# A change to a kernel

A Trainium2 kernel in Tile. Each change is traced through the code before it is run; then its result is given, and at the end why.

## The inputs

From the reference program:

~~~python
D_MODEL = 1024
BATCH = 1
SEQ = 256
DEPTH = 1
CONV_DIM = 1024
CONV_WIDTH = 3
DIFF_HEADS = 8
DIFF_HEAD_DIM = 64
DIFF_V_DIM = 2 * DIFF_HEAD_DIM
Q_BLOCK = 128
N_BUCKETS = 32
MAX_DISTANCE = 128
MEM_LEN = 256
CROSS_HEADS = 4
CROSS_HEAD_DIM = D_MODEL // CROSS_HEADS
PEER_HEADS = 8
N_KEYS = 128
N_EXPERTS = N_KEYS * N_KEYS
PEER_TOPK = 16
PEER_DK = 256
PEER_DK_HALF = PEER_DK // 2
PEER_CHUNK = 128
IN_SPLITS = [CONV_DIM, CONV_DIM, CONV_DIM,
             DIFF_HEADS * 2 * DIFF_HEAD_DIM,
             DIFF_HEADS * 2 * DIFF_HEAD_DIM,
             DIFF_HEADS * DIFF_V_DIM,
             D_MODEL, D_MODEL]
IN_COLS = sum(IN_SPLITS)
DEPTH_2 = 2
N_A = DEPTH_2 // 2
N_B = DEPTH_2 - N_A
HEAD_DIM = 64
MIX_WIDTH = D_MODEL
MEM_HEADS = 4
MEM_WIDTH = MEM_HEADS * HEAD_DIM
MAIN_WIDTH = MIX_WIDTH - MEM_WIDTH
POOL_WINDOWS = (2, 4, 8, 16)
POOL_GROUPS = len(POOL_WINDOWS)
POOL_GROUP_DIM = MAIN_WIDTH // POOL_GROUPS
SWA_Q_HEADS = MAIN_WIDTH // HEAD_DIM
WINDOW = 128
def setup_inputs(seed=0):
    out = dict(first_inputs(seed))
    for name, value in second_inputs(seed + 1).items():
        if name != "x":
            out[name + "_2"] = value
    return out
def setup_inputs(seed=0):
    import zlib
    import numpy as np
    out = dict(_drawn_inputs(seed))
    spreads = {}
    factors = {'lambda_q1': 5.273,
     'lambda_k2': 8.0,
     'subln_g': 6.29,
     'norm_cross_g': 8.0,
     'norm_mem_g': 8.0,
     'norm_ffn_g': 8.0,
     'w_pq': 3.941,
     'sub_keys': 3.964,
     'peer_u': 4.354,
     'peer_v': 3.938,
     'norm_mix_2': 4.254,
     'pool_scale_2': 4.228,
     'kv_norm_2': 8.0,
     'k_norm_2': 8.0,
     'q_norm_2': 23.104,
     'mem_norm_2': 8.0,
     'mem_q_norm_2': 8.0,
     'mem_k_norm_2': 8.0,
     'sinks_2': 64.0,
     'norm_mlp_2': 5.459}
    for name, (base, spread) in spreads.items():
        noise = np.random.default_rng([zlib.crc32(name.encode()), seed]).standard_normal(out[name].shape)
        drawn = base * np.exp(spread * noise) if base else spread * noise
        out[name] = __import__('jax').numpy.asarray(drawn.astype(out[name].dtype))
    for name, factor in factors.items():
        out[name] = (out[name] * factor).astype(out[name].dtype)
    return out
~~~

## The kernel

This version passes the check below. Parts that the changes do not touch are left out, as marked.

~~~python
import math
from contextlib import ExitStack
import concourse.bass as bass
import concourse.tile as tile
from concourse import mybir
from concourse._compat import with_exitstack
F32 = mybir.dt.float32
F32R = mybir.dt.float32r
F16 = mybir.dt.float16
I32 = mybir.dt.int32
U32 = mybir.dt.uint32
AF = mybir.ActivationFunctionType
OP = mybir.AluOpType
AX = mybir.AxisListType
P = 128
T = 256
KC = 8
NEG = -1e30
OUT = (6, 7, 0, 1, 2, 3, 4, 5)
QSLOT = (0, 3, 1, 4, 2, 5, 6, 9, 7, 10, 8, 11)
EARLY, LATE = ((0, 1, 2, 3, 4, 5), (6, 7)), ((0, 1, 4, 5), (2, 3), (6, 7))
PARTS = ((0, 32), (32, 56), (56, 92), (92, 128))
N_FIRST = 64
GSCALE = 2.0 ** 15
_FIELDS = (
    ("g_mix", 8), ("one", 1), ("ident", 128), ("iota", 128), ("blk", 2),
    ("g_cross", 8), ("g_mem", 8), ("g_ffn", 8), ("g_final", 8),
    ("conv", 24), ("subln", 1), ("lamv", 256), ("pool_scale", 6), ("g_kv", 8),
    ("g_mix2", 16), ("g_memn2", 16), ("g_mlp2", 16), ("kn", 1), ("qn", 1), ("mqn", 2), ("mkn", 2),
    ("sinks", 12),
)
OFF = {}
_o = 0
for _n, _w in _FIELDS:
    OFF[_n] = (_o, _o + _w)
    _o += _w
N_SMALL, N_FAST = _o, 8
def plan(main, units, new_first=False):
    n = max([len(main)] + [a + len(b) for a, b in units])
    rank = lambda f: f.rank
    out = []
    for i in range(n):
        now = sorted(((i - a, b) for a, b in units if 0 <= i - a < len(b)), key=lambda t: t[0])
        mid = sorted((f for k, b in (now if new_first else now[::-1]) for f in b[k][0]), key=rank)
        if i < len(main):
            main[i].mid += mid
            out.append(main[i])
        else:
            out += mid
        out += sorted((f for k, b in now for f in b[k][1]), key=rank)
    return out
def within(main, items, first=0, last=None):
    last = len(main) if last is None else last
    k, n = 0, last - first
    for i in range(n):
        want = (len(items) * (i + 1)) // n
        main[first + i].mid += items[k:want]
        k = want
    return main
@with_exitstack
def tile_two_blocks(ctx: ExitStack, tc: tile.TileContext, d: dict, outT: bass.AP):
    nc = tc.nc
    ctx.enter_context(tc.manual_schedule())
    sb = ctx.enter_context(tc.tile_pool(name="sb", bufs=1))
    pp = ctx.enter_context(tc.tile_pool(name="pp", bufs=1, space=bass.MemoryType.PSUM))
    V, S, TE = nc.vector, nc.scalar, nc.tensor
    hook = d.get("hook")
    if hook: V, S, TE = hook.wrap(V, 'DVE'), hook.wrap(S, 'Activation'), hook.wrap(TE, 'PE')
    WB, LB, RB = 3, 2, 4
    late = []
    def lin_ps(shape):
        return pp.tile(shape, F32, name="lin_ps", tag="lin", bufs=2)
    def acc_ps():
        return pp.tile([P, 2, 512], F32, name="acc_ps", tag="acc", bufs=2)
    def misc_ps(shape):
        return pp.tile(shape, F32, name="misc_ps", tag="misc", bufs=2)
    def tmp(n, tag="tmp", bufs=3, dt=F32):
        return sb.tile([P, n], dt, name=tag, tag=tag, bufs=bufs)
    def mul(out, a, b):
        V.tensor_tensor(out, a, b, op=OP.mult)
    def add(out, a, b):
        V.tensor_tensor(out, a, b, op=OP.add)
    def sub(out, a, b):
        V.tensor_tensor(out, a, b, op=OP.subtract)
    def stt(out, a, s, b, op0, op1):
        V.scalar_tensor_tensor(out, a, s, b, op0=op0, op1=op1)
    def acopy(out, a, scale=1.0):
        S.activation(out, a, AF.Copy, scale=scale)
    small = sb.tile([P, N_SMALL], F32, name="small")
    x = sb.tile([P, KC, T], F32, name="x")
    nc.scalar.dma_start(small[:, :N_FAST], d["small"][:, :N_FAST])
    nc.scalar.dma_start(small[:, N_FAST:], d["small"][:, N_FAST:])
    def C(name, i=0, n=None):
        a, b = OFF[name]
        return small[:, a + i:(b if n is None else a + i + n)]
    ident = C("ident")
    one = C("one")
    hA = [sb.tile([P, KC, T], F32R, name=f"hA{i}") for i in range(2)]
    acc = sb.tile([P, T], F32, name="acc")
    rbc = sb.tile([P, T], F32, name="rbc")
    def part(i, dt=F32):
        a, b = PARTS[i]
        return sb.tile([P, (b - a) * T], dt, name=f"part{i}", tag=f"part{i}", bufs=1)
    class Arena:
        def __init__(self, t):
            self.t, self.o = t, 0
        def take(self, *shape):
            n = math.prod(shape)
            v = self.t[:, self.o:self.o + n]
            self.o += n
            if len(shape) == 1:
                return v
            names = " ".join(f"a{i}" for i in range(len(shape)))
            return v.rearrange(f"p ({names}) -> p {names}", **{f"a{i}": s for i, s in enumerate(shape)})
    class Step:
        def __init__(self, run, src=None):
            self.mid, self.hold, self.rank = [], 0, 0
            self.run, self.src, self.label = run, src, getattr(run, 'label', run.__qualname__.split('.<locals>.')[-2])
    def flush():
        while late:
            late.pop(0)()
    def middle(step):
        for s in step.mid:
            s.run()
        flush()
        if hook: hook.label = step.label
    def execute(steps, loads, opening):
        lin = [s for s in steps if s.src is not None]
        state = {"load": 0, "hi": 0, "lo": 0}
        def upto(what, f, n):
            while state[what] < min(len(lin), n):
                f(lin[state[what]])
                state[what] += 1
        def load(s):
            s.raw = sb.tile([P, 1024], F32, name="raw", tag="raw", bufs=RB)
            nc.sync.dma_start(s.raw, s.src)
        def high(s):
            s.hi = sb.tile([P, 1024], F32R, name="whi", tag="whi", bufs=WB)
            acopy(s.hi, s.raw)
        def low(s):
            s.lo = sb.tile([P, 1024], F32R, name="wlo", tag="wlo", bufs=LB)
            sub(s.lo, s.raw, s.hi)
        done = 0
        for n in range(RB):
            loads[n]()
            upto("load", load, n + 1)
        for n in range(WB):
            opening[n]()
            upto("hi", high, n + 1)
            flush()
            upto("lo", low, min(n + 1, LB))
        upto("load", load, LB + RB)
        for s in steps:
            if hook: hook.label = s.label
            if s.src is None:
                s.run()
                flush()
                continue
            def ahead(n):
                upto("hi", high, n + WB)
                upto("lo", low, n + LB)
                upto("load", load, n + LB + RB)
            done += 1
            s.ahead = lambda n=0: ahead(done + n)
            s.run(s.hi, s.lo)
            if not s.hold:
                s.ahead()
            flush()
    def fm(w, c, act, evac, order=EARLY):
        passes = []
        for n in range(len(order) + 1):
            passes += [(k, a, 0) for a in range(2) for ks in order[n:n + 1] for k in ks]
            passes += [(k, 0, 1) for ks in order[max(n - 1, 0):n] for k in ks]
        def run(hi, lo):
            ws = [v.rearrange("p (k n) -> p k n", k=KC) for v in (hi, lo)]
            ps = lin_ps([P, T])
            for n, (k, a, b) in enumerate(passes):
                TE.matmul(ps, ws[a][:, k], act[b][:, k], start=n == 0, stop=n == 3 * KC - 1)
            middle(step)
            evac(c, ps)
        run.label = 'fm:' + evac.__qualname__.split('.<locals>.')[-1 if 'lambda' not in evac.__qualname__ else -2] + str(c)
        step = Step(run, w[c])
        return step
    def tm(w, u, act, evac):
        st = {}
        def half(h):
            def run(hi, lo):
                wh = hi.rearrange("p (k n) -> p k n", k=4)
                wl = lo.rearrange("p (k n) -> p k n", k=4)
                if h == 0:
                    st["ps"] = lin_ps([P, 2, T])
                ps = st["ps"]
                for k in range(4):
                    for tt in range(2):
                        a0 = act[0][:, 4 * h + k, tt * P:(tt + 1) * P]
                        TE.matmul(ps[:, tt], a0, wh[:, k], start=h == 0 and k == 0 and tt == 0, stop=False,
                                  skip_group_check=True)
                        TE.matmul(ps[:, tt], a0, wl[:, k], start=False, stop=False, skip_group_check=True)
                for k in range(4):
                    for tt in range(2):
                        a1 = act[1][:, 4 * h + k, tt * P:(tt + 1) * P]
                        TE.matmul(ps[:, tt], a1, wh[:, k], start=False, stop=h == 1 and k == 3, skip_group_check=True)
                middle(out[h])
                if h == 1:
                    evac(u, ps)
            return run
        out = [Step(half(h), w[u, h]) for h in range(2)]
        return out
    def split(hi, lo, src):
        acopy(hi, src)
        late.append(lambda: sub(lo, src, hi))
    def gain_split(dst, c, src, g):
        acopy(dst[0][:, c], src, scale=g)
        late.append(lambda: stt(dst[1][:, c], src, g, dst[0][:, c], OP.mult, OP.subtract))
    def rsqrt(ms):
        n = ms.shape[1]
        y, t = tmp(n, "rs_y", 4), tmp(n, "rs_t", 2)
        V.tensor_scalar(y.bitcast(I32), ms.bitcast(I32), -0.5, 1597463007.0, op0=OP.mult, op1=OP.add)
        for _ in range(3):
            stt(t, y, -0.5, y, OP.mult, OP.mult)
            mul(t, t, ms)
            stt(y, t, 1.5, y, OP.add, OP.mult)
        return y
    def spread_tokens(out, col):
        for tt in range(2):
            TE.transpose(out[:, tt * P:(tt + 1) * P], col(tt), ident)
    def token_sums(key, sq, chunks=1):
        ps = AT["sum", key] = misc_ps([P, 2])
        for tt in range(2):
            for c in range(chunks):
                a = sq[:, c, tt * P:(tt + 1) * P] if chunks > 1 else sq[:, tt * P:(tt + 1) * P]
                TE.matmul(ps[:, tt:tt + 1], a, one, start=c == 0, stop=c == chunks - 1)
    def add_square(c, src):
        t = acc if c == 0 else tmp(T, "t1k", 4)
        S.activation(t, src, AF.Square)
        if c:
            late.append(lambda: add(acc, acc, t))
    def fold(sq, n):
        add(sq[:, :n], sq[:, :n], sq[:, n:2 * n])
    def token_scale(key, eps=1e-6):
        ms = tmp(2, "ms", 2)
        V.tensor_scalar(ms, AT.pop(("sum", key)), 1.0 / 1024, eps, op0=OP.mult, op1=OP.add)
        y = rsqrt(ms)
        R[key] = sb.tile([P, 2], F32, name="r_" + key)
        V.tensor_copy(R[key], y)
    def token_row(key, bc):
        ps = misc_ps([P, T])
        spread_tokens(ps, lambda tt: R[key][:, tt:tt + 1].to_broadcast([P, P]))
        acopy(bc, ps)
    def scaled(r, s, name):
        q = sb.tile([P, 2], F32, name=name)
        V.tensor_scalar(q, r, s, None, op0=OP.mult)
        return q
    steps = []
    R, AT = {}, {}
    def do(f, *a):
        def run():
            if hook: hook.label = f.__name__ + str([q for q in a if isinstance(q, (int, str))])
            f(*a)
        run.label = f.__name__
        return Step(run)
    def ranked(rank, f):
        f.rank = rank
        return f
    def scale_unit(key, sq, bc=None, also=(), chunks=1):
        last = [do(token_scale, key)] + list(also)
        return ([([], [do(token_sums, key, sq, chunks)]), (last, [])]
                + ([([], [do(token_row, key, bc)])] if bc is not None else []))
    def dump(name, f):
        if "dbg_" + name in d:
            steps.append(do(lambda: nc.sync.dma_start(d["dbg_" + name], f())))
    a0 = Arena(part(0, F32R))
    r1 = [a0.take(KC, T) for _ in range(2)]
    r2 = [a0.take(KC, T) for _ in range(2)]
    a1 = Arena(part(1))
    kF = a1.take(KC, T)
    bias = a1.take(8, T)
    o_at = a1.take(KC, T)
    a2 = Arena(part(2))
    qF = a2.take(KC, T)
    vT = a2.take(2, 1024)
    thc = a2.take(KC, T)
    tha = a2.take(KC, T)
    upad = [a2.take(2 + T) for _ in range(2)]
    r2bc = a2.take(T)
    a3 = Arena(part(3))
    memx = a3.take(KC, T)
    ckF = a3.take(KC, T)
    m1 = ckF
    sq_m = ckF.rearrange("p c t -> p (c t)")
    cvT = a3.take(2, 1024)
    e_bufs = [a3.take(2, T) for _ in range(2)]
    s_bufs = [a3.take(2, T) for _ in range(2)]
    aT_bufs = [a3.take(2, T) for _ in range(2)]
    sq_a = a3.t[:, a3.o - 2048:a3.o].rearrange("p (c t) -> p c t", c=KC)
    def load_x(c):
        nc.sync.dma_start(x[:, c:c + 2], d["xT"][:, c:c + 2])
    def start_norm(n):
        if n < 2:
            for c in range(4 * n, 4 * n + 4):
                gain_split(hA, c, x[:, c], C("g_mix", c, 1))
        else:
            for c in (0, 4):
                S.activation(sq_a[:, c:c + 4], x[:, c:c + 4], AF.Square)
    def start_scales():
        mul(r2bc, rbc, rbc)
        R["r8"] = scaled(R["mix"], 0.125, "r8")
        V.memset(upad[0][:, 0:2], 0.0)
        V.memset(upad[1][:, 0:2], 0.0)
        t = tmp(128)
        lv = C("lamv").rearrange("p (a b n) -> p a b n", a=2, b=2)
        mul(t.rearrange("p (a n) -> p a n", a=2), lv[:, :, 0], lv[:, :, 1])
        l2 = tmp(2, "lam2", 1)
        V.tensor_reduce(l2, t.rearrange("p (a n) -> p a n", a=2), axis=AX.X, op=OP.add)
        S.activation(l2, l2, AF.Exp)
        nl = sb.tile([P, 1], F32, name="nlam")
        sub(nl, l2[:, 1:2], l2[:, 0:1])
        V.tensor_scalar(nl, nl, -(0.8 - 0.6 * math.exp(0.0)), None, op0=OP.add)
        R["nlam"] = nl
        sg = sb.tile([P, 1], F32, name="subg")
        V.tensor_scalar(sg, C("subln"), 1.0 - (0.8 - 0.6 * math.exp(0.0)), None, op0=OP.mult)
        R["subg"] = sg
    def mem_chunk(c):
        gain_split(r2, c, memx[:, c], C("g_mem", c, 1))
    def mem_square(n):
        S.activation(sq_m[:, 1024 * n:1024 * (n + 1)], memx[:, 4 * n:4 * n + 4], AF.Square)
    def ev_v(dst, rname):
        def f(u, ps):
            for tt in range(2):
                acopy(dst[:, tt, u * T:(u + 1) * T], ps[:, tt], scale=R[rname][:, tt:tt + 1])
        return f
    def ev_copy(dst):
        return lambda c, ps: acopy(dst[:, c], ps)
    def ev_k(dst, bc):
        return lambda c, ps: mul(dst[:, c], ps, bc())
    def ev_cc(c, ps):
        R["tcc"] = tmp(T, "t1k", 4)
        mul(R["tcc"], ps, r2bc)
    def ev_cx(c, ps):
        u = upad[c % 2]
        mul(u[:, 2:], ps, R["tcc"])
        cv = tmp(T, "t1k", 4)
        acopy(cv, u[:, 2:], scale=C("conv", 16 + c, 1))
        stt(cv, u[:, 1:1 + T], C("conv", 8 + c, 1), cv, OP.mult, OP.add)
        stt(cv, u[:, 0:T], C("conv", c, 1), cv, OP.mult, OP.add)
        R["cv"] = cv
    def ev_cb(c, ps):
        y = tmp(T)
        mul(y, ps, R["cv"])
        split(r1[0][:, c], r1[1][:, c], y)
    def ev_gc(c, ps):
        t = tmp(T)
        mul(t, ps, rbc)
        S.activation(t, t, AF.Tanh, scale=0.5)
        stt(thc[:, c], t, 1.0, rbc, OP.add, OP.mult)
    def ev_ga(c, ps):
        t = tmp(T)
        mul(t, ps, rbc)
        S.activation(tha[:, c], t, AF.Tanh, scale=0.5)
    def at_logits(h):
        ps = AT["l"] = acc_ps()
        for qb, o in ((1, 0), (0, T)):
            nk = P * (qb + 1)
            for c in range(2):
                TE.matmul(ps[:, c, o:o + nk], qF[c * 64:(c + 1) * 64, h, qb * P:(qb + 1) * P],
                          kF[c * 64:(c + 1) * 64, h, :nk], start=True, stop=True)
    def at_exps(h):
        nb, sm = tmp(4, "nb", 4), tmp(4, "sm", 4)
        for qb, o in ((1, 0), (0, T)):
            nk, s = P * (qb + 1), s_bufs[qb]
            stt(s[:, :, :nk], AT["l"][:, :, o:o + nk], R["r8"][:, qb:qb + 1],
                bias[:, h:h + 1, T - nk:].to_broadcast([P, 2, nk]), OP.mult, OP.add)
            V.tensor_reduce(nb[:, 2 * qb:2 * qb + 2], s[:, :, :nk], axis=AX.X, op=OP.max, negate=True)
            for c in range(2):
                n = 2 * qb + c
                S.activation(e_bufs[qb][:, c, :nk], s[:, c, :nk], AF.Exp, bias=nb[:, n:n + 1],
                             accum_out=sm[:, n:n + 1])
        AT["sm"] = sm
    def at_probs(h):
        sm = AT["sm"]
        V.reciprocal(sm, sm)
        s2_ = sm.rearrange("p (b c) -> p b c", b=2)[:, :, 1]
        mul(s2_, s2_, R["nlam"].to_broadcast([P, 2]))
        for qb in (1, 0):
            nk, s, e = P * (qb + 1), s_bufs[qb], e_bufs[qb]
            V.tensor_scalar(e[:, 1, :nk], e[:, 1, :nk], sm[:, 2 * qb + 1:2 * qb + 2], None, op0=OP.mult)
            stt(s[:, 0, :nk], e[:, 0, :nk], sm[:, 2 * qb:2 * qb + 1], e[:, 1, :nk], OP.mult, OP.add)
    def at_transpose(h):
        ps = misc_ps([P, 2, T])
        for qb in range(2):
            for kb in range(qb + 1):
                TE.transpose(ps[:, kb, qb * P:(qb + 1) * P], s_bufs[qb][:, 0, kb * P:(kb + 1) * P], ident)
        aT = aT_bufs[h % 2]
        acopy(aT[:, 0], ps[:, 0])
        acopy(aT[:, 1, P:], ps[:, 1, P:])
    ms_at = sb.tile([P, 16], F32, name="ms_at")
    def at_out(h):
        aT = aT_bufs[h % 2]
        ps = AT["o"] = misc_ps([P, T])
        TE.matmul(ps, vT[:, 0, h * P:(h + 1) * P], aT[:, 0], start=True, stop=False, skip_group_check=True)
        TE.matmul(ps[:, P:], vT[:, 1, h * P:(h + 1) * P], aT[:, 1, P:], start=False, stop=True,
                  skip_group_check=True)
    def at_square(h):
        V.tensor_copy(o_at[:, h], AT["o"])
        AT["sq"] = tmp(T, "t1k", 4)
        S.activation(AT["sq"], AT["o"], AF.Square)
    def at_sums(h):
        ps = AT["ss"] = misc_ps([P, 2])
        for tt in range(2):
            TE.matmul(ps[:, tt:tt + 1], AT["sq"][:, tt * P:(tt + 1) * P], one, start=True, stop=True)
    def at_mean(h):
        V.tensor_scalar(ms_at[:, 2 * h:2 * h + 2], AT["ss"], 1.0 / 128, 1e-5, op0=OP.mult, op1=OP.add)
    def at_scale():
        AT["r"] = rsqrt(ms_at)
    def at_row(h):
        ps = AT["row"] = misc_ps([P, T])
        spread_tokens(ps, lambda tt: AT["r"][:, 2 * h + tt:2 * h + tt + 1].to_broadcast([P, P]))
    def at_norm(h):
        y = tmp(T)
        stt(y, AT["row"], R["subg"], o_at[:, h], OP.mult, OP.mult)
        split(r2[0][:, h], r2[1][:, h], y)
# ... lines 422 to 442 left out
    def ev_convout(c, ps):
        mul(m1[:, c], ps, thc[:, c])
    def ev_attnout(c, ps):
        t = tmp(T)
        stt(t, tha[:, c], 1.0, ps, OP.add, OP.mult)
        add(t, t, m1[:, c])
        split(r1[0][:, c], r1[1][:, c], t)
    def ev_mix(c, ps):
        stt(x[:, c], ps, 0.5, x[:, c], OP.mult, OP.add)
        gain_split(hA, c, x[:, c], C("g_cross", c, 1))
        add_square(c, x[:, c])
# ... lines 454 to 468 left out
    def cross_scales():
        R["rx16"] = scaled(R["cross"], 1.0 / 16, "r_cross16")
    def softmax_rows(ps, scales, nb_scale, e):
        nb, sm = tmp(2, "nb", 4), tmp(2, "sm", 4)
        V.tensor_reduce(nb, ps[:, :, :T], axis=AX.X, op=OP.max, negate=True)
        mul(nb, nb, nb_scale)
        for i in range(2):
            S.activation(e[:, i], ps[:, i, :T], AF.Exp, bias=nb[:, i:i + 1], scale=scales[i],
                         accum_out=sm[:, i:i + 1])
        return sm
    def divide_rows(e, sm):
        V.reciprocal(sm, sm)
        for i in range(2):
            V.tensor_scalar(e[:, i], e[:, i], sm[:, i:i + 1], None, op0=OP.mult)
    def cr_logits(h):
        ps = AT["l"] = acc_ps()
        for tt in range(2):
            for k in range(2):
                TE.matmul(ps[:, tt, :T], qF[:, 2 * h + k, tt * P:(tt + 1) * P], ckF[:, 2 * h + k],
                          start=k == 0, stop=k == 1)
    def cr_exps(h):
        AT["cr", h] = softmax_rows(AT["l"], [R["rx16"][:, tt:tt + 1] for tt in range(2)], R["rx16"], e_bufs[h % 2])
    def cr_probs(h):
        divide_rows(e_bufs[h % 2], AT["cr", h])
    def cr_turn(h):
        tr_pair(e_bufs[h % 2], aT_bufs[h % 2])
    def tr_pair(e, dst):
        ps = acc_ps()[:, 0].rearrange("p (m t) -> p m t", m=2)
        for tt in range(2):
            for m in range(2):
                TE.transpose(ps[:, m, tt * P:(tt + 1) * P], e[:, tt, m * P:(m + 1) * P], ident)
        acopy(dst, ps)
    def cr_out(h):
        for j in range(2):
            ps = AT["o", j] = misc_ps([P, T])
            for m in range(2):
                TE.matmul(ps, cvT[:, m, h * T + j * P:h * T + (j + 1) * P], aT_bufs[h % 2][:, m],
                          start=m == 0, stop=m == 1)
    def cr_split(h):
        for j in range(2):
            split(r1[0][:, 2 * h + j], r1[1][:, 2 * h + j], AT["o", j])
# ... lines 510 to 512 left out
    units = [(2, scale_unit("cross", acc, also=[do(cross_scales)]))]
    for h, (a, b) in enumerate(((4, 10), (8, 16), (14, 22), (19, 23))):
        units += [(a, [([], [do(cr_logits, h)]), ([do(cr_exps, h)], []), ([do(cr_probs, h)], []),
                       ([], [do(cr_turn, h)])]), (b, [([], [do(cr_out, h)]), ([do(cr_split, h)], [])])]
    steps += plan(main, units)
    def ev_co(c, ps):
        add(x[:, c], ps, x[:, c])
        gain_split(r2, c, x[:, c], C("g_ffn", c, 1))
        add_square(c, x[:, c])
# ... lines 522 to 540 left out
    iota4 = sb.tile([P, P, 4], F16, name="iota4")
    ij16 = rbc.bitcast(F16).rearrange("p (a t) -> p a t", a=2)
    g16 = acc.bitcast(F16).rearrange("p (a t) -> p a t", a=2)
    g_lo = sb.tile([P, T], F32, name="g_lo")
    top_i = tp_u = sh_u = None
    def peer_scales():
        nonlocal top_i, tp_u, sh_u
        u = tmp(2 * T, "two", 2, U32)
        top_i = u[:, 0:T].rearrange("p (c k) -> p c k", c=16)
        tp_u, sh_u = u[:, T:T + P].rearrange("p (h k) -> p h k", h=8), u[:, T + P:]
        nc.gpsimd.dma_start(keys, d["keysT"])
        V.tensor_copy(iota4, C("iota").unsqueeze(2).to_broadcast([P, P, 4]))
    def hf_chunk(c):
        t = tmp(T)
        stt(t, x[:, c], C("g_ffn", c, 1), rbc, OP.mult, OP.mult)
        split(hA[0][:, c], hA[1][:, c], t)
    def ev_pq(c, ps):
        acopy(qP[:, c], ps)
    def pq_scores(c):
        ps = misc_ps([P, 2, P])
        for tt in range(2):
            TE.matmul(ps[:, tt], qP[:, c, tt * P:(tt + 1) * P], keys[:, c], start=True, stop=True)
        for tt in range(2):
            acopy(sc[tt][:, c], ps[:, tt], scale=R["ffn"][:, tt:tt + 1])
# ... lines 565 to 573 left out
    def open_part(i):
        a, b = PARTS[i]
        st[i] = part(i).rearrange("p (i t) -> p i t", t=T)
    def where(c):
        for i, (a, b) in enumerate(PARTS):
            if a <= c < b:
                return st[i][:, c - a]
    def tk_keys(tt, c):
        v, i, s = top_v[:, c], top_i[:, c], sc[tt][:, c]
        V.max(v[:, 0:8], s)
        V.max_index(i[:, 0:8], v[:, 0:8], s)
        V.match_replace(s2, v[:, 0:8], s, -3e38)
        V.max(v[:, 8:16], s2)
        V.max_index(i[:, 8:16], v[:, 8:16], s2)
    def tk_cand(tt):
        v4 = top_v.rearrange("p (h c) k -> p h c k", c=2)
        v1, v2 = v4[:, :, 0], v4[:, :, 1]
        add(cand[:, :, 0:16], v2, v1[:, :, 0:1].to_broadcast([P, 8, 16]))
        for h in range(8):
            add(cand[:, h, 16:72].rearrange("p (a b) -> p a b", a=7),
                v1[:, h, 1:8].unsqueeze(2).to_broadcast([P, 7, 8]),
                v2[:, h, 0:8].unsqueeze(1).to_broadcast([P, 7, 8]))
        add(cand[:, :, 72:80], v1[:, :, 8:16], v2[:, :, 0:1].to_broadcast([P, 8, 8]))
    def tk_top(h):
        v, i, s = tv[:, h], tp_u[:, h], cand[:, h]
        V.max(v[:, 0:8], s)
        V.max_index(i[:, 0:8], v[:, 0:8], s)
        V.match_replace(s2[:, 0:80], v[:, 0:8], s, -3e38)
        V.max(v[:, 8:16], s2[:, 0:80])
        V.max_index(i[:, 8:16], v[:, 8:16], s2[:, 0:80])
    def tk_gates():
        e3 = ee.rearrange("p (h k) -> p h k", h=8)
        sub(e3, tv, tv[:, :, 0:1].to_broadcast([P, 8, 16]))
        S.activation(ee, ee, AF.Exp)
        sm = tmp(8, "gsum", 1)
        V.tensor_reduce(sm, e3, axis=AX.X, op=OP.add)
        V.reciprocal(sm, sm)
        mul(e3, e3, sm.unsqueeze(2).to_broadcast([P, 8, 16]))
# ... lines 612 to 626 left out
    def tk_tables(c):
        f4 = top_i.rearrange("p (h c) k -> p c k h", c=2)[:, c]
        V.tensor_copy(tab.rearrange("p (a h n) -> p a h n", a=16, h=8),
                      f4.unsqueeze(3).to_broadcast([P, 16, 8, 4]))
# ... lines 631 to 646 left out
    def tk_floats():
        for n in range(2):
            V.tensor_copy(fl[n], d16[:, n])
    def tk_turn():
        AT["tk"] = ps = misc_ps([P, 3, P])
        for n, src in enumerate((fl[0], fl[1], ee)):
            TE.transpose(ps[:, n], src, ident)
    def tk_turned(tt):
        cols, ps = slice(tt * P, (tt + 1) * P), AT["tk"]
        acopy(ij16[:, :, cols], ps[:, 0:2])
        acopy(g16[:, 0, cols], ps[:, 2], scale=GSCALE)
        stt(g_lo[:, cols], ps[:, 2], GSCALE, g16[:, 0, cols], OP.mult, OP.subtract)
    def topk(tt, first, last):
        items = [(10, do(tk_keys, tt, c)) for c in range(16)] + [(10, do(tk_cand, tt))]
        items += [(8, do(tk_top, h)) for h in range(8)] + [(6, do(tk_gates)), (9, do(tk_decode))]
        items += [(w, do(tk_gather, c, s)) for c in range(2) for s, w in enumerate((15, 11, 24))] + [(2, do(tk_floats))]
        total, at, by = sum(w for w, _ in items), 0, [[] for _ in range(last - first)]
        for w, f in items:
            at += w
            by[(at * (last - first) - 1) // total].append(f)
        return [(first, [(b, []) for b in by]), (last, [([], [do(tk_turn)]), ([do(tk_turned, tt)], [])])]
    prog = {"chunks": 0, "tokens": 0}
    GW = {}
    def ev_u(c, ps):
        t0, a = prog["tokens"], where(c)
        if t0 < T:
            S.activation(a[:, t0:], ps[:, t0:], AF.Gelu)
        if t0:
            g = tmp(T)
            S.activation(g[:, :t0], ps[:, :t0], AF.Gelu)
            stt(a[:, :t0], a[:, :t0], 1.0 / GSCALE, g[:, :t0], OP.mult, OP.mult)
        prog["chunks"] = c + 1
    def gate_hot(q):
        ts_ = slice(4 * q, 4 * q + 4)
        hot = []
        for a in range(2):
            h = tmp(T, "t1k", 4).bitcast(F16).rearrange("p (i n) -> p i n", n=4)
            V.tensor_tensor(h, iota4, ij16[:, a, ts_].unsqueeze(1).to_broadcast([P, P, 4]), op=OP.is_equal)
            hot.append(h)
        gj = tmp(1024, "two", 2, F16).rearrange("p (a i n) -> p a i n", a=2, n=4)
        mul(gj[:, 0], hot[1], g16[:, 0, ts_].unsqueeze(1).to_broadcast([P, P, 4]))
        GW[q] = hot, gj
    def gate_low(q):
        hot, gj = GW[q]
        for n in range(4):
            acopy(gj[:, 1, :, n], hot[1][:, :, n], scale=g_lo[:, 4 * q + n:4 * q + n + 1])
    def gate_sum(q):
        if q % 2 == 0:
            GW["ps"] = acc_ps().rearrange("p a (b i) -> p (a b) i", i=P)
        (i_hot, _), gj = GW.pop(q)
        for n in range(4):
            o = GW["ps"][:, 4 * (q % 2) + n]
            for a in range(2):
                TE.matmul(o, gj[:, a, :, n], i_hot[:, :, n], start=a == 0, stop=a == 1, skip_group_check=True)
    def gate_store(q):
        n, t0 = prog["chunks"], 8 * (q // 2)
        w = GW["ps"].rearrange("p t i -> p i t")
        for i, (a, b) in enumerate(PARTS):
            m = min(max(n, a), b)
            if m > a:
                o = st[i][:, 0:m - a, t0:t0 + 8]
                stt(o, w[:, a:m], 1.0 / GSCALE, o, OP.mult, OP.mult)
            if m < b:
                acopy(st[i][:, m - a:b - a, t0:t0 + 8], w[:, m:b])
        prog["tokens"] = t0 + 8
# ... lines 712 to 731 left out
    def wa_split(c):
        w = tmp(2 * T, "two", 2, F32R)
        wa[c] = w[:, :T], w[:, T:]
        split(wa[c][0], wa[c][1], where(c))
# ... lines 736 to 753 left out
    B = {}
    def open_b():
# ... lines 756 to 766 left out
        B["gains"] = g = sb.tile([P, KC + 3], F32, name="gains")
# ... lines 768 to 770 left out
        B["gf2"] = g2 = sb.tile([P, KC, 2], F32, name="gf2")
        V.memset(g2, 1.0)
        mul(g2[:, :, 1], C("g_final"), C("g_final"))
        B["nsink"] = sb.tile([P, 12], F32, name="nsink")
# ... lines 775 to 794 left out
    def mem2_chunk(c):
        S.activation(B["sqm"][:, c * T:(c + 1) * T], B["mem"][:, c], AF.Square)
        for l in range(2):
            gain_split(B["p0"] if l == 0 else B["p1"], c, B["mem"][:, c], C("g_memn2", 8 * l + c, 1))
    def head_sums(key, vals):
        n = len(vals)
        ps = AT["hs", key] = AT["free"].rearrange("p (t n) -> p t n", t=2) if key == "qc" else misc_ps([P, 2, 2 * n])
        for c in range(n):
            for tt in range(2):
                TE.matmul(ps[:, tt, 2 * c:2 * c + 2], AT["sq", key][c][:, tt * P:(tt + 1) * P], C("blk"),
                          start=True, stop=True, skip_group_check=True)
    def head_squares(key, vals):
        AT["sq", key] = [tmp(T, "t1k", 4) for _ in vals]
        for c, v in enumerate(vals):
            S.activation(AT["sq", key][c], v(), AF.Square)
    def head_scales(key, rkey, n):
        rcol, a = R[rkey], AT["hs", key]
        r2 = tmp(2, "hs_r2", 2)
        stt(r2, rcol, 1.0 / 64, rcol, OP.mult, OP.mult)
        ms = tmp(16, "hs_ms", 2)[:, :2 * n]
        m3 = ms.rearrange("p (t n) -> p t n", t=2)
        for tt in range(2):
            V.tensor_scalar(m3[:, tt], a[:, tt], r2[:, tt:tt + 1], 1e-6, op0=OP.mult, op1=OP.add)
        y = rsqrt(ms)
        R["h", key] = r = sb.tile([P, 2, n], F32, name="rh_" + key)
        mul(r, y.rearrange("p (t n) -> p t n", t=2), rcol.unsqueeze(2).to_broadcast([P, 2, n]))
    def head_unit(key, rkey, vals, pause=0):
        first, sums = do(head_squares, key, vals), do(head_sums, key, vals)
        return (([([first], []), ([], [sums])] if pause else [([first], [sums])])
                + [([do(head_scales, key, rkey, 2 * len(vals))], [])])
# ... lines 825 to 827 left out
        def wide():
            AT["wide"] = []
            for c in range(2):
                w = tmp(2 * P, "tmp").rearrange("p (t h n) -> p t h n", t=2, h=2)
                V.tensor_copy(w, R["h", key][:, :, first + 2 * c:first + 2 * c + 2].unsqueeze(3).to_broadcast([P, 2, 2, 64]))
                AT["wide"].append(w)
        def rows():
            ps = AT["rows"] = misc_ps([P, 2, T])
            for c in range(2):
                spread_tokens(ps[:, c], lambda tt: AT["wide"][c][:, tt].rearrange("p h n -> p (h n)"))
        def fin():
            for c in range(2):
                stt(vals[c](), vals[c](), B["gains"][:, gain:gain + 1], AT["rows"][:, c], OP.mult, OP.mult)
        head, (scales, _) = head_unit(key, rkey, list(others) + vals)
        return [head, (scales + [do(wide)], []), ([], [do(rows)]), ([do(fin)], [])]
    def ev_to(name, *sub_):
        def f(c, ps):
            a = B[name]
            for i in sub_:
                a = a[i]
            acopy(a[:, c], ps)
        return f
    def ev_tokens(name, l, rkey):
        def f(u, ps):
            a = B[name] if l is None else B[name][l]
            for tt in range(2):
                acopy(a[:, tt], ps[:, tt], scale=R[rkey][:, tt:tt + 1])
        return f
    def later(name):
        return LateB(B, name)
# ... lines 858 to 867 left out
    def ot_evac(tt):
        V.tensor_copy(B["ot"][:, tt, :512], wa["ps"][tt][:, 0])
        acopy(B["ot"][:, tt, 512:], wa["ps"][tt][:, 1])
    def ot_turn():
        AT["ot"] = [acc_ps() for _ in range(2)]
        for c in range(KC):
            ps = AT["ot"][c // 4][:, (c % 4) // 2, (c % 2) * T:(c % 2 + 1) * T]
            for tt in range(2):
                TE.transpose(ps[:, tt * P:(tt + 1) * P], B["ot"][:, tt, c * P:(c + 1) * P], ident)
    def ot_add(n):
        add(x[:, 2 * n:2 * n + 2], AT["ot"][n // 2][:, n % 2].rearrange("p (c t) -> p c t", c=2), x[:, 2 * n:2 * n + 2])
    def ot_split(c):
        gain_split(hA, c, x[:, c], B["gains"][:, c:c + 1])
    def ot_square(n):
        S.activation(B["sq"][:, 4 * n:4 * n + 4], x[:, 4 * n:4 * n + 4], AF.Square)
    def ot_sums():
        ps = AT["ots"] = misc_ps([P, 2, 2])
        for tt in range(2):
            for c in range(KC):
                TE.matmul(ps[:, tt], B["sq"][:, c, tt * P:(tt + 1) * P], B["gf2"][:, c], start=c == 0, stop=c == KC - 1,
                          skip_group_check=True)
    def ot_scales():
        m, r = tmp(4, "ot_m", 1), tmp(2, "ot_r", 1)
        s1, s2_ = AT["ots"][:, :, 0], AT["ots"][:, :, 1]
        V.tensor_scalar(m[:, 0:2], s1, 1.0 / 1024, 1e-6, op0=OP.mult, op1=OP.add)
        V.reciprocal(r, m[:, 0:2])
        mul(r, r, s2_)
        V.tensor_scalar(m[:, 2:4], r, 1.0 / 1024, 1e-6, op0=OP.mult, op1=OP.add)
        y = rsqrt(m)
        for key in ("final", "mix2_0"):
            R[key] = sb.tile([P, 2], F32, name="r_" + key)
        V.tensor_copy(R["final"], y[:, 0:2])
        mul(R["mix2_0"], y[:, 0:2], y[:, 2:4])
    def final_chunk(c):
        stt(x[:, c], x[:, c], C("g_final", c, 1), acc, OP.mult, OP.mult)
    def me_logits(l, c):
        ps = AT["ml", c] = acc_ps()
        for i in range(2):
            o = i * 64
            for tt in range(2):
                TE.matmul(ps[:, i, tt * T:(tt + 1) * T], B["qm"][o:o + 64, c, tt * P:(tt + 1) * P],
                          B["mk"][l][o:o + 64, c], start=tt == 0, stop=tt == 1, skip_group_check=True)
    def me_exps(key, c):
        ps = AT["ml", c].rearrange("p i (t m) -> p (i t) m", t=2)
        r = R["h", key][:, :, 2 * c:2 * c + 2]
        nb, sm = tmp(4, "nb", 4), tmp(4, "sm", 4)
        V.tensor_reduce(nb, ps, axis=AX.X, op=OP.max, negate=True)
        mul(nb.rearrange("p (i t) -> p t i", i=2), nb.rearrange("p (i t) -> p t i", i=2), r)
        for i in range(2):
            for tt in range(2):
                n = 2 * i + tt
                S.activation(B["me"][c][:, n], ps[:, n], AF.Exp, bias=nb[:, n:n + 1], scale=r[:, tt, i:i + 1],
                             accum_out=sm[:, n:n + 1])
        AT["me", c] = sm
    def me_probs(c):
        sm, e = AT["me", c], B["me"][c]
        V.reciprocal(sm, sm)
        for n in range(4):
            V.tensor_scalar(e[:, n], e[:, n], sm[:, n:n + 1], None, op0=OP.mult)
    def me_turn(c):
        ps = acc_ps()
        for i in range(2):
            for tt in range(2):
                for m in range(2):
                    o = m * T + tt * P
                    TE.transpose(ps[:, i, o:o + P], B["me"][c][:, 2 * i + tt, m * P:(m + 1) * P], ident)
        acopy(B["mT"][c].rearrange("p (i m) t -> p i (m t)", i=2), ps)
    def me_out(l, c):
        ps = AT["mo", c] = misc_ps([P, T])
        for i in range(2):
            h = 2 * c + i
            for m in range(2):
                TE.matmul(ps[i * 64:(i + 1) * 64], B["mv"][l][:, m, h * 64:(h + 1) * 64], B["mT"][c][:, 2 * i + m],
                          start=m == 0, stop=m == 1, skip_group_check=True)
    def me_split(c):
        split(B["p0"][0][:, 6 + c], B["p0"][1][:, 6 + c], AT["mo", c])
    def mem_att(l, c, key):
        return [([], [do(me_logits, l, c)]), ([do(me_exps, key, c)], []), ([do(me_probs, c)], []),
                ([], [do(me_turn, c)]), ([], [do(me_out, l, c)]), ([do(me_split, c)], [])]
    GRP = ((0, 0), (0, 1), (1, 1), (2, 2), (2, 3), (3, 3))
    def ev_main(u, ps):
        for tt in range(2):
            acopy(B["uT"][:, tt, u * T:(u + 1) * T], ps[:, tt], scale=R["mix2_0"][:, tt:tt + 1])
    def pool_means(u):
        ps = misc_ps([P, 2, T])
        for j in range(2):
            c = 2 * u + j
            g0, g1 = GRP[c]
            for g, lo, hi in ((g0, 0, P),) if g0 == g1 else ((g0, 0, 64), (g1, 64, P)):
                f = slice(c * P + lo, c * P + hi)
                TE.matmul(ps[lo:hi, j], B["uT"][:, 0, f], B["pm"][:, g, 0:T], start=True, stop=False,
                          skip_group_check=True)
                TE.matmul(ps[lo:hi, j, P:], B["uT"][:, 1, f], B["pm"][:, g, T:], start=False, stop=True,
                          skip_group_check=True)
        acopy(B["q"][:, 2 * u:2 * u + 2], ps)
    def pool_mix(pair):
        AT["po"] = acc_ps()
        for oc in range(3):
            kcs = ((0, 1), (0, 1, 2), (1, 2))[oc]
            first = 7 * pair + (0, 2, 5)[oc]
            ps = AT["po"][:, oc // 2, (oc % 2) * T:(oc % 2 + 1) * T]
            for n, k in enumerate(kcs):
                TE.matmul(ps, B["pw"][:, first + n], B["q"][:, 3 * pair + k], start=n == 0 and oc != 1,
                          stop=n == len(kcs) - 1, skip_group_check=True)
    def pool_split(pair):
        for oc in range(3):
            c, ps = 3 * pair + oc, AT["po"][:, oc // 2, (oc % 2) * T:(oc % 2 + 1) * T]
            gain_split(B["p0"], c, ps, C("pool_scale", c, 1))
    def pool_unit(pair):
        return [([], [do(pool_mix, pair)]), ([do(pool_split, pair)], [])]
    def ev_out(c, ps):
        add(x[:, c], ps, x[:, c])
        gain_split(hA, c, x[:, c], C("g_mlp2", c, 1))
        add_square(c, x[:, c])
    def panels(w, act, last_evac):
        n, st_ = w.shape[0], {}
        def part_(k, o, hi, lo):
            h = act(k)
            ps = st_["ps"][o // 4][:, (o % 4) // 2, (o % 2) * T:(o % 2 + 1) * T]
            c = slice(o * P, (o + 1) * P)
            TE.matmul(ps, hi[:, c], h[0], start=k == 0 and o % 2 == 0, stop=False, skip_group_check=True)
            TE.matmul(ps, hi[:, c], h[1], start=False, stop=False, skip_group_check=True)
            TE.matmul(ps, lo[:, c], h[0], start=False, stop=k == n - 1, skip_group_check=True)
        def evac(o, m):
            ps = st_["ps"][o // 4][:, (o % 4) // 2].rearrange("p (c t) -> p c t", c=2)[:, o % 2:o % 2 + m]
            add(x[:, o:o + m], ps, x[:, o:o + m])
            flush()
            last_evac(o, m)
# ... lines 996 to 1009 left out
                    def parts(k, *os_):
                        for o in os_:
                            part_(k, o, *((hi, lo) if k == n - 1 else st_["w"]))
# ... lines 1013 to 1031 left out
        def ev_up(c, ps):
            if c < LAG - 1:
                acopy(B["q"][:, c], ps)
            else:
                up_split(c, ps)
        def up_split(c, a):
            t, q = tmp(T), tmp(T)
            stt(t, a, 0.0, rbc, OP.max, OP.mult)
            h = hid[c] = [B["p1"][i][:, c % KC] for i in range(2)]
            S.activation(h[0], t, AF.Square)
            mul(q, t, t)
            late.append(lambda: sub(h[1], q, h[0]))
        def up_late(c):
            up_split(c, B["q"][:, c])
            flush()
# ... lines 1047 to 1055 left out
    LAG = 5
# ... lines 1057 to 1075 left out
    def ev_down0(o, n):
        for c in range(o, o + n):
            gain_split(hA, c, x[:, c], C("g_mix2", 8 + c, 1))
# ... lines 1079 to 1084 left out
    def kv_split(c):
        gain_split(B["p1"], c, x[:, c], C("g_kv", c, 1))
    def sw_logits(c):
        if c < 3:
            ps = acc_ps()
            AT["sl", c] = [ps[:, i] for i in range(2)]
        else:
            AT["sl", c] = [AT.pop("spare") if (c, i) == (3, 0) else misc_ps([P, 3 * P]) for i in range(2)]
        for i in range(2):
            o = i * 64
            for qb, at in ((1, 0), (0, T)):
                nk = P * (qb + 1)
                TE.matmul(AT["sl", c][i][:, at:at + nk], B["q"][o:o + 64, c, qb * P:(qb + 1) * P], B["k"][o:o + 64, c // 3, :nk],
                          start=qb == 1, stop=qb == 0, skip_group_check=True)
    def sw_exps(c, key, n):
# ... lines 1100 to 1103 left out
        for qb, at in ((1, 0), (0, T)):
# ... lines 1105 to 1108 left out
            V.tensor_reduce(nb[:, 2 * qb:2 * qb + 2], s[:, :, :nk], axis=AX.X, op=OP.max, negate=True)
        V.tensor_tensor(n2, n2, nsink, op=OP.min)
        add(e2, sink, n2)
        for qb, at in ((1, 0), (0, T)):
# ... lines 1113 to 1118 left out
    def sw_probs(c):
        sm, es = AT["sw", c]
        add(sm, sm, es)
        V.reciprocal(sm, sm)
        for qb, at in ((1, 0), (0, T)):
            nk, s = P * (qb + 1), B["s"][c % 4][:, :, at:at + P * (qb + 1)]
            for i in range(2):
                r = sm[:, 2 * qb + i:2 * qb + i + 1]
                V.tensor_scalar(s[:, i, :nk], s[:, i, :nk], r, None, op0=OP.mult)
    def sw_turn(c):
        for i in range(2):
            ps = lin_ps([P, 2, T])
            for qb in range(2):
                for kb in range(qb + 1):
                    o = kb * P + (0 if qb else T)
                    TE.transpose(ps[:, kb, qb * P:(qb + 1) * P], B["s"][c % 4][:, i, o:o + P], ident)
            acopy(B["aT"][c % 4][i][:, 0], ps[:, 0])
            acopy(B["aT"][c % 4][i][:, 1, P:], ps[:, 1, P:])
    def sw_out(c):
        ps = AT["so", c] = lin_ps([P, T])
        for i in range(2):
            kv = QSLOT[2 * c + i] // 3
            o = ps[i * 64:(i + 1) * 64]
            TE.matmul(o, B["v"][:, 0, kv * 64:(kv + 1) * 64], B["aT"][c % 4][i][:, 0], start=True, stop=False,
                      skip_group_check=True)
            TE.matmul(o[:, P:], B["v"][:, 1, kv * 64:(kv + 1) * 64], B["aT"][c % 4][i][:, 1, P:], start=False,
                      stop=True, skip_group_check=True)
    def sw_split(c):
        split(B["p0"][0][:, c], B["p0"][1][:, c], AT["so", c])
    def swa(c, key, n):
        turn = [([do(sw_probs, c)], []), ([], [do(sw_turn, c)])] if c < 3 else [([do(sw_probs, c)], [do(sw_turn, c)])]
        return [([], [do(sw_logits, c)]), ([do(sw_exps, c, key, n)], [])] + turn + [
                ([], [do(sw_out, c)]), ([do(sw_split, c)], [])]
    def spare():
        AT["spare"] = ps = misc_ps([P, 512])
        AT["free"] = ps[:, 3 * P:3 * P + 12]
    qs = [lambda c=c: B["q"][:, c] for c in range(6)]
    def x_square(n):
        S.activation(B["sq"][:, 4 * n:4 * n + 4], x[:, 4 * n:4 * n + 4], AF.Square)
# ... lines 1158 to 1163 left out
    at = ((8, "qb", 0),) + at[1:]
    units += [(n, swa(c, *key)) for c, (n, *key) in enumerate(at)]
    def ev_out1(o, n):
        for c in range(o, o + n):
            gain_split(hA, c, x[:, c], C("g_mlp2", 8 + c, 1))
# ... lines 1169 to 1172 left out
    def ev_down1(o, n):
        nc.sync.dma_start(outT[o:o + n].rearrange("c p t -> p c t"), x[:, o:o + n])
    steps += mlp(1, ev_down1)
    execute(steps, [lambda c=c: load_x(c) for c in range(0, KC, 2)], [lambda n=n: start_norm(n) for n in range(WB)])
class LateB:
    def __init__(self, B, name, get=None):
        self.get = get or (lambda: B[name])
    def __getitem__(self, i):
        return self.get()[i]
def _layout(inputs):
    import numpy as np
    def c(a):
        return np.ascontiguousarray(np.asarray(a), dtype=None)
    def fm(w):
        n = w.shape[1] // P
        return c(w.reshape(KC, P, n, P).transpose(2, 1, 0, 3).reshape(n, P, 1024))
    def tmw(w):
        u = w.shape[1] // T
        return c(w.reshape(2, 4, P, u, T).transpose(3, 0, 2, 1, 4).reshape(u, 2, P, 1024))
    def tok(a):
        return c(np.asarray(a).reshape(T, KC, P).transpose(2, 1, 0))
# ... lines 1194 to 1196 left out
    w = i["w_in"][0]
    for n, name in enumerate(("cb", "cc", "cx", "q", "k", "v", "gc", "ga")):
        part = w[:, n * 1024:(n + 1) * 1024]
        out["w_" + name] = tmw(part) if name == "v" else fm(part)
# ... lines 1201 to 1222 left out
    for g in range(4):
        for t in range(T):
            n = min(t + 1, 2 << g)
            pm[g, t + 1 - n:t + 1, t] = f32(1) / f32(n)
            pm[g, t, t] -= f32(1)
# ... lines 1228 to 1252 left out
    def put(name, a):
        lo, hi = OFF[name]
        s[:, lo:hi] = a
    def cols(g):
        return np.asarray(g).reshape(-1, P).T
# ... lines 1258 to 1275 left out
def kernel(**inputs):
# ... lines 1277 to 1282 left out
    for name, a in lay.items():
        arrays[f"in_{name}_dram"] = a
        aps[name] = nc.dram_tensor(f"in_{name}_dram", a.shape, mybir.dt.from_np(a.dtype), kind="ExternalInput").ap()
    out = nc.dram_tensor("out_0_dram", (KC, P, T), F32, kind="ExternalOutput").ap()
# ... lines 1287 to 1292 left out
~~~

## The check

Each version is built for the chip and then run in the instruction-level simulator with its race detector on. The run must end, and the outputs must be finite and agree with the reference within bounds. A version can fail by a data race, a semaphore race, a deadlock, NaN or inf, wrong values, a read of memory that it has not written, or a refusal by the build. The simulator fills memory that was never written with NaN and refuses most reads of bytes that still belong to an earlier tile. Tile gives a tile its slot at its first write; tiles of one tag take their slots in the order in which the code first writes them, while other ready work may be reordered; a deadlock over slots is found when the kernel is built.

## Change 1, to the kernel above

~~~diff
--- before.py
+++ after.py
@@ -66,7 +66,7 @@
     V, S, TE = nc.vector, nc.scalar, nc.tensor
     hook = d.get("hook")
     if hook: V, S, TE = hook.wrap(V, 'DVE'), hook.wrap(S, 'Activation'), hook.wrap(TE, 'PE')
-    WB, LB, RB = 3, 2, 4
+    WB, LB, RB = 3, 3, 3
     late = []
     def lin_ps(shape):
         return pp.tile(shape, F32, name="lin_ps", tag="lin", bufs=2)
@@ -141,9 +141,9 @@
             s.lo = sb.tile([P, 1024], F32R, name="wlo", tag="wlo", bufs=LB)
             sub(s.lo, s.raw, s.hi)
         done = 0
-        for n in range(RB):
-            loads[n]()
-            upto("load", load, n + 1)
+        for n, f in enumerate(loads):
+            f()
+            upto("load", load, min(n + 1, RB))
         for n in range(WB):
             opening[n]()
             upto("hi", high, n + 1)
~~~

### Trace

1. Hunk 1 sets `WB, LB, RB` from 3, 2, 4 to 3, 3, 3: tag "wlo" gets 3 slots instead of 2, tag "raw" 3 instead of 4, and `ahead` and the prologue use the new numbers. Hunk 2 runs over every entry of `loads` instead of `range(RB)`, and caps the weight loads at `min(n + 1, RB)`. PSUM tags, shapes and engine operands are untouched.

2. Is any `load_x` lost? `loads` is built from `range(0, KC, 2)`, giving c = 0, 2, 4, 6, so four entries. With RB = 3 the old loop would have dropped c = 6. The new loop runs all four, so x is fully written. The weight loads go 1, 2, 3, 3, so raw 0, 1 and 2 take the three slots and no fourth is requested early.

3. Space: a "raw" tile is [P, 1024] F32, 4096 bytes per partition. A "wlo" tile is [P, 1024] F32R, also 4096 bytes. One slot is removed and one added, so the two tags still hold 6 × 4096 = 24576 bytes.

4. Prologue, n = 0, 1, 2. `opening[n]()` is `start_norm(n)`; `opening` has WB = 3 entries, unchanged. Then `upto("hi", high, n + 1)` makes hi n from raw n, `flush()` follows, and `upto("lo", low, min(n + 1, LB))` makes lo n. At n = 2 the cap is now 3, so lo 2 is created here; it reads raw 2 and hi 2, both written just before. After the loop hi 0..2 and lo 0..2 exist, each in a fresh slot.

5. `upto("load", load, LB + RB)` still means 6. Raw 3, 4, 5 are requested with three slots, evicting raw 0, 1, 2. Is a reader of those emitted later? Their readers are `acopy(s.hi, s.raw)` and `sub(s.lo, s.raw, s.hi)`, and both have been emitted for 0..2 by step 4. The loads therefore wait only on earlier instructions.

6. First step, done = 1: the matmuls of step 0 read hi 0 and lo 0 before `s.ahead()`. Then hi reaches 4 (index 3, evicting hi 0), lo reaches 4 (index 3, evicting lo 0), load reaches 7 (index 6, evicting raw 3). Raw 3 had its high and low emitted in this same call, ahead of the load.

7. Middle trip, done = 20: hi index 22 evicts 19, lo index 22 evicts 19, raw index 25 evicts 22. Index 19 is the step just run, and raw 22 has just been read by high and low. At the end each `upto` stops at `len(lin)`, so nothing is requested past the list.

8. Does `low` ever precede `high` of the same step, now that the margins are equal? In `ahead`, `upto("hi", high, n + WB)` precedes `upto("lo", low, n + LB)` with WB = LB = 3, so `s.hi` exists by then. The Vector `sub` waits on the Scalar copy, which waits on its raw DMA and on PE releasing hi; all of these are earlier in the code.

9. Held steps: `panel`, `panels` and `v_step` are partly left out and may call `s.ahead(n)` with another argument. In general the newest lo index is done + n + LB - 1, so its victim is done + n - 1 whatever LB is. The hi victim is the same index as before, since WB did not change. Raw's victim is done + n + LB - 1, precisely the last index whose low was emitted in that call. So a held weight tile is evicted at the same point as with two wlo slots; `st_["w"]` gains no new conflict.

10. Could SP block in a cycle? Load 6 now waits for `low` of index 3, which waits for wlo slot 0, hence the matmuls of step 0. In the old version it waited for low 2. Step 0's matmuls need x and raw 0, whose DMAs precede load 6 on SP. Later SP transfers can be delayed by this, but no earlier instruction waits on them. The prefetch distance LB + RB stays 6.

11. Ordering and values: the raw, whi and wlo tiles are ordinary pool tiles, so Tile supplies the waits for slot reuse. The same split hi/lo values are computed, and each matmul reads the same operands.

12. Weighing: no fault was found. The riskiest new access is the raw load into only three slots while raw data still awaits its `low`; it is closed by `upto("lo", low, n + LB)` standing before `upto("load", load, n + LB + RB)`. What remains is the unprinted code in the panels, where a direct use of these constants cannot be excluded. The forecast is a pass.

Verdict before the run: it passes the check (chance of passing: 92 in 100).

### Result

The version passed the check.

## Why change 1 passed

A near version read memory that it had not written, or went out of bounds:

~~~text
RuntimeError: Attempt to read data for sbuf tensor x_64 (id: 7) accessed memory that's uninitialized
~~~

From that version to this one:

~~~diff
--- before.py
+++ after.py
@@ -142,7 +142,7 @@
             sub(s.lo, s.raw, s.hi)
         done = 0
-        for n in range(RB):
-            loads[n]()
-            upto("load", load, n + 1)
+        for n, f in enumerate(loads):
+            f()
+            upto("load", load, min(n + 1, RB))
         for n in range(WB):
             opening[n]()
~~~

The change could most easily have broken in the opening loop, because `RB` counted both raw slots and calls of `loads`. `loads` has four entries, c = 0, 2, 4, 6, and `load_x(c)` writes `x[:, c:c + 2]`. In the kernel before the change, `RB` was 4, so `for n in range(RB)` ran all four.

With `RB` at 3, that loop ends after c = 4 and nothing loads `x[:, 6:8]`. `start_norm(1)` then runs `gain_split(hA, c, x[:, c], ...)` for c = 4 to 7. The near version keeps the old loop, and its message reports an uninitialized read of `x_64`; the message names no instruction, so the read of chunk 6 is likely the one refused.

`for n, f in enumerate(loads): f()` runs all four calls whatever `RB` is. `min(n + 1, RB)` keeps the opening weight loads to three, one per raw slot. Each later raw load is emitted after the `low` that last reads its slot. The deciding rule, that every byte is written before its first read, comes from the code and the message.

On a chip. No chip run of this version is shown, and a pass in the simulator leaves that open.

The trace in hindsight. Step 2 decided it: it lists c = 0, 2, 4, 6 and says the old loop "would have dropped c = 6", which the near version's message confirms. The recount agrees: 6 × 4096 = 24576 bytes; `load` reaches 6 in the prologue and 7 after the first step; load 6 evicts raw 3, where four slots made it evict raw 2.

Step 12 names the reuse of raw slots as the riskiest access, but the near run shows that the coverage of `loads` was the sharper danger; step 2 had already closed it. Step 9 rests partly on the left-out `panel`, `panels` and `v_step`. The pass settles, in the simulator, the doubt in step 12 about hidden uses of the constants.

To carry over. When a buffer-count constant is changed, check every loop that uses it as a trip count, and confirm that a list indexed by that loop is still run to its end.
